# A change to a kernel

A Trainium2 kernel in raw Bass. Each change is traced through the code before it is run; then its result is given, and at the end why.

## The inputs

From the reference program:

~~~python
D_MODEL = 1024
BATCH = 1
SEQ = 256
DEPTH = 2
MEM_LEN = 256
MLA_HEADS = 8
MLA_NOPE = 64
MLA_ROPE = 32
MLA_V = 64
Q_LORA = 384
KV_LORA = 256
ROPE_THETA = 10000.0
Q_BLOCK = 128
HG_HEADS = 4
HG_KDIM = 128
HG_VDIM = 128
HG_CHUNK = 64
MEM_HEADS = 4
MEM_HDIM = 128
D_FF = 2816
N_BRANCH = 3
NORM_EPS = 1e-6
MLA_QK = MLA_NOPE + MLA_ROPE
HG_K = HG_HEADS * HG_KDIM
HG_V = HG_HEADS * HG_VDIM
MEM_W = MEM_HEADS * MEM_HDIM
IN_SPLITS = (Q_LORA, KV_LORA, MLA_ROPE, HG_K, HG_K, HG_V, HG_V, MEM_W, N_BRANCH * D_MODEL)
D_IN = sum(IN_SPLITS)
CHUNK = 64
MIX_WIDTH = D_MODEL
RWKV_HEADS = 8
RWKV_HEAD_DIM = 64
RWKV_WIDTH = RWKV_HEADS * RWKV_HEAD_DIM
DECAY_LORA = 64
ICL_LORA = 64
GATE_LORA = 128
RWKV_IN = 3 * RWKV_WIDTH + DECAY_LORA + ICL_LORA + GATE_LORA
RET_HEADS = 4
RET_QK_DIM = 64
RET_V_DIM = 128
RET_QK_WIDTH = RET_HEADS * RET_QK_DIM
RET_V_WIDTH = RET_HEADS * RET_V_DIM
RET_IN = 2 * RET_QK_WIDTH + 2 * RET_V_WIDTH
PROJ_WIDTH = RWKV_IN + RET_IN
LN_X_EPS = 64e-5
def setup_inputs(seed=0):
    out = dict(first_inputs(seed))
    for name, value in second_inputs(seed + 1).items():
        if name != "x":
            out[name + "_2"] = value
    return out
def setup_inputs(seed=0):
    import zlib
    import numpy as np
    out = dict(_drawn_inputs(seed))
    spreads = {}
    factors = {'q_lat_norm': 8.0,
     'kv_lat_norm': 6.675,
     'hg_out_norm': 3.937,
     'mem_norm': 8.0,
     'ffn2_norm': 2.922,
     'k_k_2': 3.215,
     'ln_x_b_2': 8.0}
    for name, (base, spread) in spreads.items():
        noise = np.random.default_rng([zlib.crc32(name.encode()), seed]).standard_normal(out[name].shape)
        drawn = base * np.exp(spread * noise) if base else spread * noise
        out[name] = __import__('jax').numpy.asarray(drawn.astype(out[name].dtype))
    for name, factor in factors.items():
        out[name] = (out[name] * factor).astype(out[name].dtype)
    return out
~~~

## The kernel

This version passes the check below. Parts that the changes do not touch are left out, as marked.

~~~python
from collections import deque
from contextlib import ExitStack
import numpy as np
import concourse.bass as bass
from concourse import mybir
ACT = mybir.ActivationFunctionType
ALU = mybir.AluOpType
AXX = mybir.AxisListType.X
F32 = mybir.dt.float32
F32R = mybir.dt.float32r
I32 = mybir.dt.int32
U8 = mybir.dt.uint8
T = 256
D = 1024
NX = 8
D_FF = 2816
NF = D_FF // 128
EPS = 1e-6
# ... lines 19 to 27 left out
SPLIT_SLOTS = 4
# ... lines 29 to 130 left out
def seed_pieces(phases):
    out, at, last = set(), 0, -SPLIT_SLOTS
    for i, ph in enumerate(phases):
# ... lines 134 to 143 left out
        for q in want:
            last = max(p + q, last + SPLIT_SLOTS)
# ... lines 146 to 198 left out
COL_INVF, COL_SIGN, COL_EPS, COL_ONE, COL_HALFNEG, COL_LNEPS, COL_NEG = range(7)
LEVELS = (1, 2, 4, 8, 16, 32, 64)
SPARE = 56 * T
# ... lines 202 to 208 left out
def constants():
# ... lines 210 to 254 left out
    row, col = i[:, None] % 64, np.arange(64)[None]
# ... lines 256 to 263 left out
def matmul(out, lhsT, rhs, start=True, stop=True, at=None):
    return lambda e: e.matmul(out, lhsT, rhs, start=start, stop=stop, skip_group_check=True, tile_position=at)
def transpose(out, a, ident):
    return lambda e: e.transpose(out, a, ident)
def activation(out, a, f, **kw):
    return lambda e: e.activation(out, a, f, **kw)
def tensor_tensor(out, a, b, op):
    return lambda e: e.tensor_tensor(out, a, b, op)
def tensor_scalar(out, a, s1, op0, s2=None, op1=None):
    if op1 is None:
        return lambda e: e.tensor_scalar(out, a, s1, None, op0)
    return lambda e: e.tensor_scalar(out, a, s1, s2, op0, op1)
def scalar_tensor_tensor(out, a, s, b, op0, op1):
    return lambda e: e.scalar_tensor_tensor(out, a, s, b, op0, op1)
# ... lines 278 to 281 left out
def memset(out, v):
    return lambda e: e.memset(out, v)
# ... lines 284 to 297 left out
class Queue:
    def __init__(self, sem):
        self.sem, self.count, self.todo = sem, 0, []
    def wait(self, other, count):
        if count:
            self.todo.append(lambda e: e.wait_ge(other.sem, count))
    def run(self, what):
        self.todo.append(what)
    def mark(self, what):
        self.count += 1
        self.todo.append(lambda e: what(e).then_inc(self.sem, 1))
        return self.count
# ... lines 310 to 322 left out
def area(k, at, *shape, dt=F32, rows=128):
    n = int(np.prod(shape))
    assert dt == U8 or at + n <= ARENA, (at, n)
    k.placed += 1
    a = k.nc.alloc_sbuf_tensor_at(f"area{k.placed}", [rows, n], dt, offset=k.arena + 4 * at)[:, :]
    if len(shape) == 1:
        return a
    names = "abcd"[:len(shape)]
    return a.rearrange(f"p ({' '.join(names)}) -> p {' '.join(names)}", **dict(zip(names, shape)))
# ... lines 332 to 337 left out
def const(k, name):
    a, b = CCOL[name]
    return k.c1[:, a:b]
def col(k, i):
    a = CCOL["cols"][0] + i
    return k.c1[:, a:a + 1]
# ... lines 344 to 365 left out
def start_weights(k, stream, seeds):
# ... lines 367 to 369 left out
    w.hi, w.lo = ([halves(nc, f"sb_{name}{i}", k.split_at[part, i], STEP if i == SEED_SLOT else 0)
                   for i in range(SPLIT_SLOTS + 1)] for part, name in enumerate(("whi", "wlo")))
# ... lines 372 to 374 left out
    w.slot, w.before, last, n = [], [], {}, 0
    for p in range(w.pieces):
        w.slot.append(SEED_SLOT if p in seeds else n % SPLIT_SLOTS)
        n += p not in seeds
        w.before.append(last.get(w.slot[p]))
        last[w.slot[p]] = p
# ... lines 381 to 398 left out
def split_hi(k, n):
# ... lines 400 to 403 left out
    w.hi_done[n] = k.act.mark(activation(w.hi[w.slot[n]], raw_piece(k, n), ACT.Copy))
# ... lines 405 to 413 left out
def split_ahead(k, p):
# ... lines 415 to 420 left out
    last = min(p + SPLIT_SLOTS - 2, len(w.hi_done) - 1)
    if last not in w.lo_done:
        split_lo(k, last)
# ... lines 424 to 441 left out
def gemm(k, out, xs, hi_ready=nothing, lo_ready=nothing, start=True, stop=True):
    pe, w = k.pe, k.w
    for i, (xh, xl) in enumerate(xs):
# ... lines 445 to 448 left out
        pe.run(matmul(out, wh, xh, start=start and i == 0, stop=False))
        lo_ready(i)
        pe.run(matmul(out, wh, xl, start=False, stop=False))
        if begins:
            pe.wait(k.dve, w.lo_done[p])
        last = i == len(xs) - 1
        end = matmul(out, wl, xh, start=False, stop=stop and last)
        if last or ends:
            count = pe.mark(end)
        else:
            pe.run(end)
# ... lines 460 to 462 left out
def gemm_rows(k, outs, xs, hi_ready=nothing, lo_ready=nothing):
    pe, w = k.pe, k.w
    for i, (xh, xl) in enumerate(xs):
# ... lines 466 to 471 left out
        last = i == len(xs) - 1
        for t, out in enumerate(outs):
            c = slice(128 * t, 128 * t + 128)
            pe.run(matmul(out, xh[:, c], wh, start=i == 0, stop=False))
            pe.run(matmul(out, xl[:, c], wh, start=False, stop=False))
            end = matmul(out, xh[:, c], wl, start=False, stop=last)
            if t == len(outs) - 1 and (last or ends):
                count = pe.mark(end)
            else:
                pe.run(end)
# ... lines 482 to 506 left out
def values(k, xs, dst, done, key, scale=None, hi_ready=nothing, lo_ready=nothing):
    us = [next_bank(k) for _ in range(2)]
    bs = [k.bank[u % 3] for u in us]
    def evacuate(count):
        k.act.wait(k.pe, count)
        for i, (u, b) in enumerate(zip(us, bs)):
            if scale is None:
                done[key] = k.act.mark(activation(dst[:, i, :], b[:, :], ACT.Copy))
            else:
                done[key] = k.act.mark(activation(dst[:, i, :], b[:, :], ACT.Copy, scale=scale[:, i:i + 1]))
# ... lines 517 to 522 left out
def preload(k, f):
    k.act.wait(k.act, k.preloaded)
    k.preloaded = k.act.mark(activation(k.scratch, const(k, "ones")[:, 0:2], f))
def scales(k, name, at=None):
    sc = State()
    if at is None:
        sc.ssq, sc.diag, sc.sq = (sbuf(k, f"{name}_{n}", [128, T])[:, :] for n in ("ssq", "diag", "sq"))
        sc.ms, sc.tm = (sbuf(k, f"{name}_{n}", [128, 2])[:, :] for n in ("ms", "tm"))
    else:
        sc.ssq, sc.diag, sc.sq = (area(k, at + T * i, T) for i in range(3))
        sc.ms, sc.tm = area(k, at + 3 * T, 2), area(k, at + 3 * T + 8, 2)
    sc.rs = sc.diag
    return sc
def square(k, sc, j, x):
    if j == 0:
        sc.ssq_done = k.pool.mark(tensor_tensor(sc.ssq, x, x, ALU.mult))
        return
    if j > 1:
        k.pool.wait(k.pool, sc.ssq_done)
    n = k.pool.mark(tensor_tensor(sc.sq, x, x, ALU.mult))
    k.pool.wait(k.pool, n)
    sc.ssq_done = k.pool.mark(tensor_tensor(sc.ssq, sc.ssq, sc.sq, ALU.add))
def in_halves(k, out, lhsT, rhs, start=True, stop=True):
# ... lines 546 to 562 stand in the diff
    sc.tm_done = pool.mark(tensor_tensor(sc.tm, sc.ms, col(k, COL_HALFNEG).to_broadcast([128, 2]), ALU.pow))
    dve.wait(pool, sc.tm_done)
    for i in range(2):
        sc.diag_done = dve.mark(tensor_scalar(sc.diag[:, 128 * i:128 * i + 128], const(k, "ident"),
                                              sc.tm[:, i:i + 1], ALU.mult))
def norm_spread(k, sc, b):
    k.pe.wait(k.dve, sc.diag_done)
# ... lines 570 to 575 stand in the diff
    k.xh_done[j] = k.act.mark(activation(xh, x, ACT.Copy, scale=g))
    def low():
        k.dve.wait(k.act, k.xh_done[j])
        k.xl_done[j] = k.dve.mark(scalar_tensor_tensor(xl, x, g, xh.bitcast(F32), ALU.mult, ALU.subtract))
    if defer:
        k.later.append(low)
    else:
        low()
def norm_next(k, j, gain, defer):
    if gain is None:
        return
    if gain[1] is not None:
        operand_tile(k, j, vec(k, gain[0], gain[1], j), defer)
    elif gain[2] is not None:
        two_norms_tile(k, j, gain, defer)
    else:
        final_tile(k, j, gain)
# ... lines 593 to 596 left out
    k.pool.wait(k.dve, k.x_done[j])
    square(k, k.sx, j, k.x[:, j, :])
def held_squares(k):
    act, pool, sx = k.act, k.pool, k.sx
    sq, added = [sx.sq, area(k, HELD, T)], {}
    for j in k.held:
        if j >= 2:
            act.wait(pool, added[j - 2])
        dst = sq[j % 2] if j else sx.ssq
        n = act.mark(activation(dst, k.x[:, j, :], ACT.Square))
        added[j] = 0
        if j:
            pool.wait(act, n)
            pool.wait(pool, added[j - 1])
            added[j] = sx.ssq_done = pool.mark(tensor_tensor(sx.ssq, sx.ssq, dst, ALU.add))
    k.held = []
def final_tile(k, j, gain):
    act, pool, sx = k.act, k.pool, k.sx
    if j == 0:
        k.last = State()
        k.last.sq, k.last.added = [sx.sq, area(k, SPARE, T)], {}
    sq, added, x = k.last.sq[j % 2], k.last.added, k.x[:, j, :]
    act.wait(k.dve, k.x_done[j])
    if j >= 2:
        act.wait(pool, added[j - 2])
    n = act.mark(activation(sx.ssq if j == 0 else sq, x, ACT.Square))
    k.x_done[j] = act.mark(activation(x, x, ACT.Copy, scale=vec(k, gain[0], None, j)))
    if j == NX - 1:
        k.last.more = (sq, n)
        return
    pool.wait(act, n)
    if j:
        pool.wait(pool, added[j - 1])
# ... lines 630 to 655 stand in the diff
    act.wait(dve, f.gain_done)
    operand_tile(k, j, f.gain[:, j:j + 1], defer)
    if j >= 2:
        act.wait(pool, f.sums[j - 2])
    dst = f.ssq if j == 0 else f.sq[j % 2]
    n = act.mark(activation(dst, k.x[:, j, :], ACT.Square, scale=vec(k, first, None, j)))
    pool.wait(act, n)
    if j:
        pool.wait(pool, f.sums[j - 1])
# ... lines 665 to 694 stand in the diff
        k.x_done[j] = dve.mark(scalar_tensor_tensor(x, x, vec(k, f.name, None, j), f.rs, ALU.mult, ALU.mult))
    for j in range(NX):
        k.later.append(lambda j=j: tile(j))
    k.two = None
def x_operands(k):
    return [(k.xh[:, j, :], k.xl[:, j, :]) for j in range(NX)]
def xh_ready(k):
    return lambda i: k.pe.wait(k.act, k.xh_done[i])
def xl_ready(k):
    return lambda i: k.pe.wait(k.dve, k.xl_done[i])
def by_scales(k, dst, b, n):
    rs = k.sx.rs.unsqueeze(1).to_broadcast([128, n, T])
    return k.dve.mark(tensor_tensor(dst, b[:, 0:n * T].rearrange("p (n t) -> p n t", n=n), rs, ALU.mult))
def opening(k, b, between):
    pe, w, X = k.pe, k.w, x_operands(k)
    low = []
    for half in range(2):
# ... lines 712 to 719 left out
        for i, (_, wh, _, _, _) in enumerate(tiles):
            if half == 0:
                pe.wait(k.act, k.xh_done[i])
            pe.run(matmul(out, wh, X[i][0], start=half == 0 and i == 0, stop=False))
        pe.wait(k.dve, w.lo_done[p])
        for i, (_, _, wl, _, _) in enumerate(tiles):
            pe.run(matmul(out, wl, X[i][0], start=False, stop=False))
        low.append((out, tiles))
    for half, (out, tiles) in enumerate(low):
        for i, (p, wh, _, _, _) in enumerate(tiles):
            if half == 0:
                pe.wait(k.dve, k.xl_done[i])
            what = matmul(out, wh, X[i][1], start=False, stop=i == NX - 1)
            if i < NX - 1:
                pe.run(what)
# ... lines 735 to 739 left out
def ffn(k, next_gain, between):
# ... lines 741 to 753 left out
    def evacuate(i):
        dve.wait(act, k.sx.rs_done)
# ... lines 756 to 764 left out
    def hidden_hi(i):
        act.wait(dve, h_done[i])
        hi_done[i] = act.mark(activation(hh[:, i, :], ht[i % 3], ACT.Copy))
    def hidden_lo(i):
        dve.wait(act, hi_done[i])
        lo_done[i] = dve.mark(remainder(hl[:, i, :], ht[i % 3], hh[:, i, :]))
    for i in range(NF + 2 + lag):
        p = i - lag
        if i < NF:
            us[i] = next_bank(k)
            b = k.bank[us[i] % 3]
            if i == 0 and whole:
                up[i] = opening(k, b, lambda: held_squares(k))
            elif i == 0:
# ... lines 779 to 786 stand in the diff
            hidden_hi(p - 2)
# ... lines 788 to 794 stand in the diff
            gate(p - 1)
        if i in between:
            between[i]()
    H = [(hh[:, i, :], hl[:, i, :]) for i in range(NF)]
    residual(k, H, 0.5, next_gain, lambda i: pe.wait(act, hi_done[i]), lambda i: pe.wait(dve, lo_done[i]))
def residual(k, xs, scale, next_gain, hi_ready, lo_ready, ahead=None, place=None):
    group, parts = ahead or (1, (len(xs),))
    held, done = place, {}
    place = dict(held or {})
    def first():
# ... lines 805 to 814 left out
    def product(j):
        if j == 0:
            first()
        if j >= group:
            u = next_bank(k)
            place[j] = (u, k.bank[u % 3][:, 0:T])
            done[j] = gemm(k, place[j][1], xs)
        return max(done[i] for i in done if place[i][0] == place[j][0])
    for j in range(NX):
        n = product(j)
        (u, b), x = place[j], k.x[:, j, :]
        k.dve.wait(k.pe, n)
# ... lines 827 to 832 stand in the diff
    k.m1 = area(k, STATE, 8, 128, dt=U8)
    at = STATE + 256
    k.cos, k.sin = area(k, at, T), area(k, at + T, T)
    at += 2 * T
    k.memn = area(k, at, NX, T)
    at += NX * T
    k.lnlb, k.neg_lnlb, k.omlb = (area(k, at + 8 * i, 8) for i in range(3))
    at = SPARE
    pos = area(k, at, T, dt=I32)
    ang, turns, rest = (area(k, at + T * (1 + i), T) for i in range(3))
    masks = area(k, at + 4 * T, 1024)
    sc = scales(k, "mem", at + 8 * T)
# ... lines 845 to 847 left out
    def load():
# ... lines 849 to 851 left out
    def angles():
# ... lines 853 to 857 left out
        k.angles = dve.mark(tensor_scalar(ang, ang, col(k, COL_INVF), ALU.mult))
    def whole_turns():
        dve.wait(dve, k.angles)
        n = dve.mark(tensor_scalar(turns, ang, 1.0 / (2 * np.pi), ALU.mult, 1.5 * 2 ** 23, ALU.add))
        dve.wait(dve, n)
        k.angles = dve.mark(tensor_scalar(turns, turns, 1.5 * 2 ** 23, ALU.subtract))
    def less_turns():
        c1 = 6.28125
        c2 = round((2 * np.pi - c1) * 2 ** 21) / 2 ** 21
        src = ang
        for part in (c1, c2, 2 * np.pi - c1 - c2):
            dve.wait(dve, k.angles)
            k.angles = dve.mark(scalar_tensor_tensor(rest, turns, -part, src, ALU.mult, ALU.add))
            src = rest
    def sines():
        dve.wait(dve, k.angles)
        n = dve.mark(tensor_scalar(rest, rest, 3.1415925, ALU.min, -3.1415925, ALU.max))
        act.wait(dve, n)
        act.run(activation(k.sin, rest, ACT.Sin))
        k.sines = act.mark(activation(k.cos, rest, ACT.Sin, scale=0.5))
    def rotary():
        dve.wait(act, k.sines)
        dve.run(tensor_scalar(k.sin, k.sin, col(k, COL_SIGN), ALU.mult))
        n = dve.mark(tensor_tensor(k.cos, k.cos, k.cos, ALU.mult))
        dve.wait(dve, n)
        k.rope_done = dve.mark(tensor_scalar(k.cos, k.cos, -2.0, ALU.mult, 1.0, ALU.add))
# ... lines 884 to 886 left out
    def bounds():
        n = dve.mark(tensor_tensor(mx, b0, b1, ALU.max))
        dve.wait(dve, n)
        dve.run(tensor_tensor(e0, b0, mx, ALU.subtract))
        n = dve.mark(tensor_tensor(e1, b1, mx, ALU.subtract))
        act.wait(dve, n)
        act.run(activation(e0, e0, ACT.Exp))
        k.bound_exps = act.mark(activation(e1, e1, ACT.Exp))
    def bounds_share():
        dve.wait(act, k.bound_exps)
        n = dve.mark(tensor_tensor(tot, e0, e1, ALU.add))
        dve.wait(dve, n)
        n = dve.mark(reciprocal(inv, tot))
        dve.wait(dve, n)
        dve.run(tensor_tensor(p0, e0, inv, ALU.mult))
        n = dve.mark(tensor_tensor(p1, e1, inv, ALU.mult))
        dve.wait(dve, n)
        n = dve.mark(tensor_tensor(p1, p0, p1, ALU.add))
        dve.run(tensor_tensor(lb[:, 0:4], p0, p0, ALU.subtract))
        dve.wait(dve, n)
        n = dve.mark(tensor_tensor(lb[:, 4:8], p1, p0, ALU.subtract))
        dve.wait(dve, n)
        dve.run(tensor_scalar(k.omlb, lb, -1.0, ALU.mult, 1.0, ALU.add))
        n = dve.mark(tensor_scalar(k.neg_lnlb, lb, 0.0, ALU.is_le, -MASKED, ALU.mult))
        dve.wait(dve, n)
        n = dve.mark(tensor_scalar(lb, lb, 1e-10, ALU.max))
        act.wait(dve, n)
        k.bound_logs = act.mark(activation(lb, lb, ACT.Ln))
    def bounds_end():
        dve.wait(act, k.bound_logs)
        n = dve.mark(tensor_tensor(k.neg_lnlb, k.neg_lnlb, lb, ALU.subtract))
        dve.wait(dve, n)
        k.lb_done = dve.mark(tensor_scalar(lb, k.neg_lnlb, -1.0, ALU.mult))
    def memory_squares():
        pool.wait(slot, k.prelude_in)
        for j in range(NX):
            square(k, sc, j, k.memn[:, j, :])
    def memory_scaled(js):
# ... lines 925 to 932 stand in the diff
    k.gh_done, k.gl_done = [0] * NX, [0] * NX
    k.memory = [(gh[:, j, :], gl[:, j, :]) for j in range(NX)]
    def tile(j):
        g, a = vec(k, "mem_norm", l, j), k.memn[:, j, :]
        k.act.wait(k.dve, k.memn_done)
        k.gh_done[j] = k.act.mark(activation(gh[:, j, :], a, ACT.Copy, scale=g))
        k.dve.wait(k.act, k.gh_done[j])
        k.gl_done[j] = k.dve.mark(scalar_tensor_tensor(gl[:, j, :], a, g, gh[:, j, :].bitcast(F32), ALU.mult,
                                                       ALU.subtract))
    for j in range(NX):
        k.later.append(lambda j=j: tile(j))
def mix1(k, l, next_gain):
# ... lines 945 to 973 left out
    def two(name, dst, i, hi_ready=nothing, lo_ready=nothing):
        def evacuate(u, b, count):
            dve.wait(pe, count)
            done[name, i] = by_scales(k, dst, b, 2)
            k.emptied[u] = (dve, done[name, i])
        pair(k, X, evacuate, hi_ready, lo_ready)
    def tiles_of(name, a, i):
        return lambda: two(name, a[:, i:i + 2, :], i)
    flush_later(k)
    memory_keys(k, m, 0, True)
    norm_sums(k, k.sx, k.bank[3])
    memory_keys(k, m, 2, False)
    norm_spread(k, k.sx, k.bank[3])
    values(k, k.memory, m.vm, done, "vm")
    two("z", m.z[:, 0:2, :], 0, xh_ready(k), xl_ready(k))
    dve.wait(act, k.sx.rs_done)
    two("z", m.z[:, 2:4, :], 2)
    two("hq", m.hq[:, 0:2, :], 0)
    gates, hg = recurrence(k, m, l)
    gates[0]()
    two("lat", m.lat[:, 0:2, :], 0)
    two("lat", m.lat[:, 2:4, :], 2)
    two("lat", m.lat[:, 4:6, :], 4)
    gates[1]()
    two("hq", m.hq[:, 2:4, :], 2)
    latents_start(k, m)
    two("hg", m.hg[:, 0:2, :], 0)
    latents_sums(k, m)
    gates[2]()
    two("hg", m.hg[:, 2:4, :], 2)
    latents_norm(k, m, l)
    values(k, X, m.vh, done, "vh", k.sx.tm)
    heads_project(k, m)
    for i in (0, 2):
        k.fillers.append(lambda i=i: two("mq", m.mq[:, i:i + 2, :], i))
    for i in range(12):
        k.fillers.append(lambda i=i: two("gate", m.gates[i], 2 * i))
# ... lines 1011 to 1015 left out
    merge(k, m, next_gain)
def memory_keys(k, m, i, first):
    act, pe = k.act, k.pe
    def evacuate(u, b, count):
        act.wait(pe, count)
        m.done["km"] = act.mark(activation(flat(m.km[:, i:i + 2, :]), b[:, :], ACT.Copy))
        k.emptied[u] = (act, m.done["km"])
    if first:
# ... lines 1024 to 1026 left out
def latents_start(k, m):
# ... lines 1028 to 1033 left out
    dve.run(tensor_tensor(t1[r, :], m.lat[r, 5, :], k.cos[r, :], ALU.mult))
# ... lines 1035 to 1038 left out
    n = dve.mark(tensor_tensor(t1[r, :], t1[r, :], sh[r, :], ALU.add))
    act.wait(dve, n)
    m.k_rot_done = act.mark(activation(m.kh[r, :, :], t1[r, :].unsqueeze(1).to_broadcast([32, 8, T]), ACT.Copy))
def latents_sums(k, m):
    pe, dve, pool = k.pe, k.dve, k.pool
    b = k.bank[5]
    one = const(k, "ones")[:, 0:2]
    pe.wait(k.act, m.lsq_done)
    for i, (k0, k1) in enumerate(((0, 3), (3, 5))):
        for t in range(2):
            for j in range(k0, k1):
                n = in_halves(k, b[:, 4 * i + 2 * t:4 * i + 2 * t + 2], m.lsq[:, j, 128 * t:128 * t + 128], one,
                              start=j == k0, stop=j == k1 - 1)
    dve.wait(pe, n)
    dve.run(tensor_scalar(m.lat_ms[:, 0:2], b[:, 0:4:2], 1.0 / 384, ALU.mult, EPS, ALU.add))
    n = dve.mark(tensor_scalar(m.lat_ms[:, 2:4], b[:, 4:8:2], 1.0 / 256, ALU.mult, EPS, ALU.add))
    pool.wait(dve, n)
    n = pool.mark(tensor_tensor(m.lat_tm, m.lat_ms, col(k, COL_HALFNEG).to_broadcast([128, 4]), ALU.pow))
    dve.wait(pool, n)
    for i in range(4):
        m.lat_diag_done = dve.mark(tensor_scalar(m.lat_diag[:, 128 * i:128 * i + 128], const(k, "ident"),
                                                 m.lat_tm[:, i:i + 1], ALU.mult))
def latents_norm(k, m, l):
# ... lines 1062 to 1064 left out
    n = pe.mark(matmul(b[:, :], const(k, "ones"), m.lat_diag))
    act.wait(pe, n)
    n = act.mark(activation(m.lat_rs, b[:, :], ACT.Copy))
# ... lines 1068 to 1072 left out
    def high():
        act.wait(dve, n)
        m.lat_hi_done = act.mark(activation(m.lat_hi, m.lat[:, 0:5, :], ACT.Copy))
# ... lines 1076 to 1079 left out
def heads_project(k, m):
# ... lines 1081 to 1083 left out
    def heads(dst, i, name):
        def evacuate(u, b, count):
            src = b[:, :].rearrange("p (n t) -> p n t", n=2)
            act.wait(pe, count)
            act.run(activation(dst[0:64, 4 * i:4 * i + 4:2, :], src[0:64], ACT.Copy))
            m.done[name] = act.mark(activation(dst[0:64, 4 * i + 1:4 * i + 4:2, :], src[64:128], ACT.Copy))
# ... lines 1090 to 1098 left out
    def rope(u, b, count):
        src = b[:, :].rearrange("p (n t) -> p n t", n=2)
        wide = lambda a: a.unsqueeze(1).to_broadcast([128, 2, T])
        dve.wait(pe, count)
        dve.run(tensor_tensor(t1, src, wide(k.cos), ALU.mult))
        n = dve.mark(swap_halves(sh, src))
# ... lines 1105 to 1108 left out
        for j in range(4):
            r = slice(32 * j, 32 * j + 32)
            m.done["qr"] = dve.mark(tensor_tensor(m.qh[64:96, j:8:4, :], t1[r], sh[r], ALU.add))
# ... lines 1112 to 1117 left out
def attend(k, m, hg):
    pe, act, dve = k.pe, k.act, k.dve
    S, R, V = k.bank[5], k.bank[6], k.bank[7]
    causal, ident = const(k, "causal"), const(k, "ident")
# ... lines 1122 to 1124 left out
    def scores(s):
# ... lines 1126 to 1130 left out
        if s < 8:
            for q, (a, z) in enumerate(parts):
# ... lines 1133 to 1141 left out
    def exponentials(s, n):
        p, c = m.p[s % 2], slice(2 * s, 2 * s + 2)
        dve.wait(pe, n)
        if s < 8:
            if s >= 2:
                dve.wait(pe, turned[s - 2])
            for q, (a, z) in enumerate(parts):
                n = dve.mark(add_and_max(p[:, a:z], S[:, a:z], causal[:, 128 * (1 - q):256], m.mx[:, 2 * s + q:2 * s + q + 1]))
            read[s] = (dve, n)
            scale, spans, src = 96.0 ** -0.5, parts, p
        else:
            n = dve.mark(reduce_max(m.mx[:, c], S[:, :].rearrange("p (q k) -> p q k", q=2)))
            scale, spans, src = 128.0 ** -0.5, ((0, T), (T, 2 * T)), S
        dve.wait(dve, n)
        n = dve.mark(tensor_scalar(m.nb[:, c], m.mx[:, c], -scale, ALU.mult))
# ... lines 1157 to 1159 left out
        for q, (a, z) in enumerate(spans):
            i = 2 * s + q
            summed[s] = act.mark(activation(p[:, a:z], src[:, a:z], ACT.Exp, scale=scale, bias=m.nb[:, i:i + 1],
# ... lines 1163 to 1165 left out
    def normalise(s):
# ... lines 1167 to 1170 left out
        for q, (a, z) in enumerate(parts if s < 8 else ((0, T), (T, 2 * T))):
            i = 2 * s + q
            ready[s] = dve.mark(tensor_scalar(p[:, a:z], p[:, a:z], m.rc[:, i:i + 1], ALU.mult))
    def turn(s):
# ... lines 1175 to 1178 left out
        if s < 8:
            for c in range(3):
                turned[s] = pe.mark(transpose(R[:, 128 * c:128 * c + 128], p[:, 128 * c:128 * c + 128], ident))
# ... lines 1182 to 1237 left out
def recurrence(k, m, l):
    pe, act, dve, pool = k.pe, k.act, k.dve, k.pool
    z, zp, zm, e1, e2, hq, hg, aa = m.z, m.zp, m.zm, m.e1, m.e2, m.hq, m.hg, m.aa
    H = k.bank[3:5]
    one = col(k, COL_ONE)
    lb = 4 * l
    w = State()
    def logarithms():
        pool.wait(dve, m.done["z", 2])
        act.wait(dve, m.done["z", 2])
        pool.run(tensor_scalar(flat(zp), flat(z), 0.0, ALU.max))
        w.clipped = pool.mark(tensor_scalar(flat(zm), flat(z), 0.0, ALU.min))
        act.run(activation(flat(e1), flat(z), ACT.Abs))
        for h in range(4):
            n2 = act.mark(activation(e2[:, h, :], z[:, h, :], ACT.Abs, bias=k.neg_lnlb[:, lb + h:lb + h + 1]))
        def exponentials():
            act.wait(act, n2)
            act.run(activation(flat(e1), flat(e1), ACT.Exp, scale=-1.0))
            w.exps = act.mark(activation(flat(e2), flat(e2), ACT.Exp, scale=-1.0))
        def logs():
            act.wait(act, w.exps)
            act.run(activation(flat(e1), flat(e1), ACT.Ln, bias=one))
            w.logs = act.mark(activation(flat(e2), flat(e2), ACT.Ln, bias=one))
        def lowered():
            dve.wait(pool, w.clipped)
            dve.wait(act, n2)
            for h in range(4):
                w.lowered = dve.mark(tensor_scalar(z[:, h, :], zp[:, h, :], -1.0, ALU.mult,
                                                   k.lnlb[:, lb + h:lb + h + 1], ALU.add))
        k.later.extend((exponentials, logs, lowered))
# ... lines 1268 to 1294 left out
        a, bank = m.qk[n % 2], H[n % 2]
# ... lines 1296 to 1304 left out
    def keep(n):
        B = 1 << n
        dve.wait(pe, product[n])
        for t in range(2):
            src = H[n % 2][:, 256 * t:256 * t + 256].rearrange("p (h n b) -> p h n b", h=4, b=B)
            dst = aa[:, :, 2 * t, :].rearrange("p h (n b) -> p h n b", b=2 * B)[:, :, :, B:2 * B]
# ... lines 1311 to 1320 left out
    def keep_diagonal():
        kept[-1] = []
        mask = k.m1[:, 7, :].unsqueeze(1).to_broadcast([128, 4, 128])
        for t in range(2):
            dve.wait(pe, product[-1, t])
            src = H[t][:, :].rearrange("p (h t) -> p h t", h=4)
            kept[-1].append(dve.mark(copy_predicated(aa[:, :, 2 * t, :], mask, src)))
    def level(n):
        B = 1 << n
# ... lines 1330 to 1361 left out
    def level_products(n):
        a = m.qk[n % 2]
        if n == 0:
            pe.wait(pool, w.first)
# ... lines 1366 to 1372 left out
    def across():
        act.wait(dve, m.done["hg", 2])
        w.gate_silu = act.mark(activation(flat(hg), flat(hg), ACT.Silu))
        dve.wait(pe, w.last)
        w.aa_done = dve.mark(tensor_copy(aa[:, :, 1, :], H[1][:, :].rearrange("p (h t) -> p h t", h=4)))
    o, sq, rs = zm, e1, e2
    half = lambda a, i: flat(a[:, 2 * i:2 * i + 2, :])
    summed, squared, gated, sums = {}, {}, {}, {}
# ... lines 1381 to 1401 left out
    def norm():
        for i in range(2):
            act.wait(pe, sums[i])
# ... lines 1405 to 1421 left out
def merge(k, m, next_gain):
# ... lines 1423 to 1486 left out
    residual(k, M, 1.0, next_gain, lambda i: pe.wait(act, hi_done[i]), lambda i: pe.wait(dve, lo_done[i]),
# ... lines 1488 to 1496 left out
def mix2(k, l, next_gain):
# ... lines 1498 to 1518 left out
    m.y, m.sq, m.rs = (area(k, (40 + 4 * i) * T, 4, T) for i in range(3))
# ... lines 1520 to 1533 left out
    residual(k, xs, 1.0, next_gain, lambda i: pe.wait(act, m.out_hi[i]), lambda i: pe.wait(dve, m.out_lo[i]),
             AHEAD2, m.place)
def plain(k, m, key, dst, free=None):
# ... lines 1537 to 1594 left out
def rwkv_prepare(k, m, l):
# ... lines 1596 to 1607 left out
    def two(name, dst, i, mu, hi_ready=nothing, lo_ready=nothing):
        def evacuate(u, b, count):
# ... lines 1610 to 1612 left out
            dve.wait(act, k.sx.rs_done)
# ... lines 1614 to 1641 left out
    before = pe.count
# ... lines 1643 to 1645 left out
    first, k.unsettled = k.unsettled, None
# ... lines 1647 to 1659 left out
    for part, name in enumerate("wag"):
        for i in range(2):
# ... lines 1662 to 1669 left out
            else:
                dst, bias = (lw, "w0") if name == "w" else (bt, "a0")
                for j in range(2):
                    low[name] = act.mark(activation(dst[:, 2 * i + j, :], b[:, T * j:T * j + T], ACT.Sigmoid,
                                                    bias=v2(bias, 2 * i + j)))
            m.freed[u] = (act, low[name])
    def decays():
        dve.wait(act, low["w"])
        for j in range(4):
            sums = dve.mark(running_sum(gc[:, j, :], const2(k, "reset"), lw[:, j, :]))
        act.wait(dve, sums)
        w.decay = act.mark(activation(flat(eg), flat(gc), ACT.Exp, scale=-step))
        pool.wait(dve, sums)
        n = pool.mark(tensor_tensor(flat(lw), flat(gc), flat(lw), ALU.subtract))
        act.wait(pool, n)
        act.run(activation(flat(lw), flat(lw), ACT.Exp, scale=-step))
# ... lines 1686 to 1806 left out
def rwkv_by_token(k, bank, tt, src, dst, center=False):
# ... lines 1808 to 1816 left out
def rwkv_products(k, m, name, i, unit=False):
# ... lines 1818 to 1820 left out
    dst, c, key = (m.rb, slice(0, 64), "bt") if name == "rb" else (m.rk, slice(64, 128), "kt")
# ... lines 1822 to 1827 left out
def rwkv_inverse(k, m):
# ... lines 1829 to 1832 left out
    x_done, t_done, w_done, a_done = {}, {}, {}, {}
# ... lines 1834 to 1856 left out
    for n in range(1, 6):
        for h in range(2):
            pe.wait(dve, x_done[h])
# ... lines 1860 to 1889 left out
    m.x_done = x_done[1]
def rwkv_chunks(k, m):
# ... lines 1892 to 1897 left out
    pe.wait(dve, max(m.x_done, done["rb"]))
    for i in range(4):
# ... lines 1900 to 1902 left out
        read[i] = act.mark(activation(m.qp[:, groups(i), :], fours(b), ACT.Copy))
# ... lines 1904 to 1906 left out
    for i in range(4):
# ... lines 1908 to 1911 left out
        if i < 3:
            h_done[i] = dve.mark(tensor_tensor(m.h[:, groups(i), :], fours(b)[:, :, 64:128],
                                               m.rk[:, groups(i), 64:128], ALU.add))
        g_done[i] = dve.mark(tensor_tensor(m.rk[:, groups(i), 0:64], fours(b)[:, :, 0:64], m.rk[:, groups(i), 0:64],
                                           ALU.add))
        m.freed[b] = (dve, g_done[i])
    pe.wait(act, done["a_tm"])
    for i in range(1, 4):
# ... lines 1920 to 1922 left out
        if i < 3:
            m_done[i] = dve.mark(tensor_tensor(m.m1[:, groups(i), :], fours(b)[:, :, 64:128],
                                               m.re[:, groups(i), 64:128], ALU.add))
        r_done[i] = dve.mark(tensor_tensor(m.rc[:, groups(i), :], fours(b)[:, :, 0:64], m.re[:, groups(i), 0:64],
                                           ALU.add))
# ... lines 1928 to 1936 left out
    def squares(h, bank, n):
        half = lambda a: a[:, :, 128 * h:128 * h + 128].rearrange("p j (i c) -> p i j c", c=64)
        src = bank[:, :].rearrange("p (i j c) -> p i j c", j=4, c=64)
        act.wait(pe, n)
        m.squared[h] = act.mark(activation(half(m.sq), src, ACT.Square))
        dve.wait(act, m.squared[h])
        dve.wait(k.pool, done["bv"])
        m.gated = dve.mark(tensor_tensor(half(m.y), src, half(m.gg), ALU.mult))
# ... lines 1945 to 1947 left out
    for i in range(3):
# ... lines 1949 to 1959 left out
        s_done = act.mark(activation(flat(m.st[i]), b[:, 0:256], ACT.Copy))
        k.emptied[u] = (act, s_done)
        if i == 0:
            preload(k, ACT.Ln)
# ... lines 1964 to 1982 left out
def rwkv_norm(k, m, h):
# ... lines 1984 to 1986 left out
    n = pe.mark(matmul(k.bank[b][:, :], const(k, "pair_ones"), m.sq[:, :, 128 * h:128 * h + 128]))
    act.wait(pe, n)
    m.logs = act.mark(activation(m.rs[:, :, 128 * h:128 * h + 128], broad(k, b), ACT.Ln, scale=1.0 / 64,
                                 bias=col(k, COL_LNEPS)))
    m.freed[b] = (act, m.logs)
def rwkv_out(k, m):
    act, dve = k.act, k.dve
    y, rs = m.y, m.rs
    m.out_hi, m.out_lo = {}, {}
    added = {}
    def high(j):
        act.wait(dve, added[j])
        m.out_hi[j] = act.mark(activation(m.y_hi[:, j, :], y[:, j, :], ACT.Copy))
# ... lines 2000 to 2004 left out
    for j in range(4):
        root = act.mark(activation(rs[:, j, :], rs[:, j, :], ACT.Exp, scale=-0.5))
# ... lines 2007 to 2009 left out
        n = dve.mark(tensor_tensor(y[:, j, :], y[:, j, :], rs[:, j, :], ALU.mult))
        dve.wait(dve, n)
        added[j] = dve.mark(tensor_tensor(y[:, j, :], y[:, j, :], m.bv[:, j, :], ALU.add))
# ... lines 2013 to 2020 left out
def retention(k, m):
    pe, act, dve, pool = k.pe, k.act, k.dve, k.pool
    done = m.done
    rot, sr, o, sq, rs = m.rot, m.sr, m.ro, m.rsq, m.rrs
# ... lines 2025 to 2028 left out
    def scores(h):
# ... lines 2030 to 2032 left out
        def product():
            pe.wait(dve, m.rotated)
            for j, (c0, c1) in enumerate(((0, 256), (256, 384))):
# ... lines 2036 to 2047 left out
    def values_of(i):
# ... lines 2049 to 2051 left out
        def product():
            pe.wait(act, done["rv"])
            pe.wait(dve, w.scores[2 * i + 1])
            for h in (2 * i, 2 * i + 1):
                s, v = T * (h % 2), slice(128 * h, 128 * h + 128)
                pe.run(matmul(bk[:, s:s + T], m.rv[:, 0, v], sr[:, h, 0:T], stop=False))
                n = pe.mark(matmul(bk[:, s + 128:s + T], m.rv[:, 1, v], sr[:, h, T:384], start=False))
            return n
        def evacuate(count):
# ... lines 2061 to 2065 left out
            if i:
                preload(k, ACT.Ln)
        unit(k, product, evacuate)
    def norm(i):
# ... lines 2070 to 2072 left out
        def product():
            pe.wait(act, w.summed[i])
            return pe.mark(matmul(bk[:, :], const(k, "ones"), sq[:, span]))
        def evacuate(count):
            act.wait(pe, count)
            n = act.mark(activation(rs[:, span], bk[:, :], ACT.Ln, scale=1.0 / 128, bias=col(k, COL_EPS)))
# ... lines 2079 to 2082 left out
            w.root = act.mark(activation(rs, rs, ACT.Exp, scale=-0.5))
        unit(k, product, evacuate)
    def finish():
        dve.wait(act, w.root)
        dve.wait(dve, w.gated[1])
        for h in range(2):
            c = slice(512 * h, 512 * h + 512)
            n = dve.mark(tensor_tensor(o[:, c], o[:, c], rs[:, c], ALU.mult))
            act.wait(dve, n)
            m.ret_hi_done = act.mark(activation(flat(m.ret_hi)[:, c], o[:, c], ACT.Copy))
# ... lines 2093 to 2098 left out
    def first():
# ... lines 2100 to 2105 left out
    return [first] + [step(scores, h) for h in (1, 2, 3)] + [step(values_of, i) for i in range(2)] + [
        norms]
def retention_out(k, m, j):
# ... lines 2109 to 2115 left out
    def evacuate(count):
        x = k.x[:, j, :]
        dve.wait(pe, count)
        k.x_done[j] = dve.mark(tensor_tensor(x, b[:, 0:T], x, ALU.add))
        k.emptied[u] = (dve, k.x_done[j])
# ... lines 2121 to 2127 left out
def gains(phases):
    names = {"f1": "ffn1_norm", "mix": "mix_norm", "f2": "ffn2_norm"}
# ... lines 2130 to 2133 left out
        out.append(("final_norm" + s, None, out[-1] if out else None) if p.endswith("norm") else
                   (names[p[2:]] + s, int(p[1])))
    return out[::-1]
def warm_up(k):
    zeros = area(k, (2 * NF + 9) * T, T)
    k.pe.wait(k.dve, k.dve.mark(memset(zeros, 0.0)))
    for i in range(WARM):
        k.pe.mark(matmul(k.bank[7][:, 0:T], zeros[:, 0:128], zeros))
# ... lines 2142 to 2150 stand in the diff
        n = k.sp.dma(slot, k.x[:, 2 * i:2 * i + 2, :], k.io["x"][:, 2 * i:2 * i + 2, :])
        for q in (k.act, k.dve, k.pool):
            q.wait(slot, n)
        if i == 0:
            load_piece(k, 0)
        for j in (2 * i, 2 * i + 1):
            norm_next(k, j, gain, True)
        if i == 0:
# ... lines 2159 to 2169 left out
def constants_ready(k):
    if k.constants:
        for q in (k.pe, k.act, k.dve, k.pool):
            q.wait(*k.constants)
        k.constants = None
def store(k):
    slot = new_slot(k, "stored")
    for j in range(0, NX, 2):
        k.sp.wait(k.dve, k.x_done[j + 1])
        n = k.sp.dma(slot, k.io["out"][:, j:j + 2, :], k.x[:, j:j + 2, :])
    k.sp.wait(slot, n)
def program(nc, io, phases=PHASES):
    with ExitStack() as ctx:
# ... lines 2183 to 2185 left out
        k.two, k.preloaded, k.hold, k.held = None, 0, True, []
        k.sp, k.pe, k.act, k.dve, k.pool = (Queue(ctx.enter_context(nc.semaphore(f"done_{n}")))
                                            for n in ("sp", "pe", "act", "dve", "pool"))
        k.psum = ctx.enter_context(nc.psum_tensor("bank", [128, 8, 512], F32))
        k.bank = [k.psum[:, i, :] for i in range(8)]
        k.x, k.vecs, k.c1 = sbuf(k, "x", [128, NX, T]), sbuf(k, "vecs", [128, NV]), sbuf(k, "c1", [128, NC1])
        k.sx, k.scratch = scales(k, "x"), sbuf(k, "scratch", [128, 2])[:, :]
# ... lines 2193 to 2195 left out
        k.xh, k.xl = (area(k, (XH + NX * i) * T, NX, T, dt=F32R) for i in range(2))
        k.x_done, k.xh_done, k.xl_done = [0] * NX, [0] * NX, [0] * NX
# ... lines 2198 to 2203 left out
        if any(p in ("A0mix", "A1mix") for p in phases):
            steps = prelude1(k)
            if not phases[0].endswith(("f1", "f2")):
                constants_ready(k)
# ... lines 2208 to 2211 left out
        for i, p in enumerate(phases):
            between = {}
            if p in ("A0f1", "A0f2", "A1f1") and steps:
                between.update({1 + j: step for j, step in enumerate(steps)})
# ... lines 2216 to 2265 left out
def kernel(**inputs):
# ... lines 2267 to 2271 left out
    io["out"] = nc.dram_tensor("out", (128, NX, T), F32, kind="ExternalOutput").ap()
# ... lines 2273 to 2275 left out
    return np.ascontiguousarray(y.transpose(2, 1, 0)).reshape(1, T, D)
~~~

## The check

Each version is built for the chip and then run in the instruction-level simulator with its race detector on. The run must end, and the outputs must be finite and agree with the reference within bounds. A version can fail by a data race, a semaphore race, a deadlock, NaN or inf, wrong values, a read of memory that it has not written, or a refusal by the build. The simulator fills memory that was never written with NaN and refuses most reads of bytes that still belong to an earlier tile.

## Change 1, to the kernel above

~~~diff
--- before.py
+++ after.py
@@ -546,17 +546,13 @@
     for e in range(2):
         n = k.pe.mark(matmul(out[half_of(e)], lhsT[:, half_of(e)], rhs, start=start, stop=stop))
     return n
-def norm_sums(k, sc, b, more=None):
+def norm_sums(k, sc, b):
     pe, dve, pool = k.pe, k.dve, k.pool
     constants_ready(k)
     one = const(k, "ones")[:, 0:2]
     pe.wait(pool, sc.ssq_done)
-    in_halves(k, b[:, 0:2], sc.ssq[:, 0:128], one, stop=not more)
-    n = in_halves(k, b[:, 2:4], sc.ssq[:, 128:256], one, start=not more, stop=not more)
-    if more:
-        pe.wait(k.act, more[1])
-        in_halves(k, b[:, 0:2], more[0][:, 0:128], one, start=False)
-        n = in_halves(k, b[:, 2:4], more[0][:, 128:256], one, start=False)
+    in_halves(k, b[:, 0:2], sc.ssq[:, 0:128], one)
+    n = in_halves(k, b[:, 2:4], sc.ssq[:, 128:256], one)
     dve.wait(pe, n)
     n = dve.mark(tensor_scalar(sc.ms, b[:, 0:4:2], 1.0 / D, ALU.mult, EPS, ALU.add))
     pool.wait(dve, n)
@@ -570,6 +566,21 @@
     n = k.pe.mark(matmul(b[:, T:2 * T], const(k, "ones"), sc.diag))
     k.act.wait(k.pe, n)
     sc.rs_done = k.act.mark(activation(sc.rs, b[:, T:2 * T], ACT.Copy))
+def norm_wide(k, sc, b, more=None):
+    pe, act = k.pe, k.act
+    constants_ready(k)
+    ones = const(k, "ones")
+    pe.wait(k.pool, sc.ssq_done)
+    n = pe.mark(matmul(b[:, 0:T], ones, sc.ssq, stop=not more))
+    if more:
+        pe.wait(act, more[1])
+        n = pe.mark(matmul(b[:, 0:T], ones, more[0], start=False))
+    act.wait(pe, n)
+    sc.rs_done = inverse_root(k, sc.rs, b[:, 0:T], scale=1.0 / D, bias=col(k, COL_EPS))
+def inverse_root(k, dst, src, **kw):
+    n = k.act.mark(activation(dst, src, ACT.Ln, **kw))
+    k.act.wait(k.act, n)
+    return k.act.mark(activation(dst, dst, ACT.Exp, scale=-0.5))
 def operand_tile(k, j, g, defer):
     x, xh, xl = k.x[:, j, :], k.xh[:, j, :], k.xl[:, j, :]
     k.act.wait(k.dve, k.x_done[j])
@@ -630,26 +641,22 @@
         sx.ssq_done = pool.mark(tensor_tensor(sx.ssq, sx.ssq, sq, ALU.add))
     added[j] = sx.ssq_done if j else 0
 def final(k):
-    pe, dve, b = k.pe, k.dve, k.bank[3]
-    norm_sums(k, k.sx, b, k.last.more)
-    pe.wait(dve, k.sx.diag_done)
-    n = pe.mark(matmul(b[:, T:2 * T], const(k, "ones"), k.sx.diag))
-    dve.wait(k.act, k.x_done[NX - 1])
-    dve.wait(pe, n)
+    dve, sx = k.dve, k.sx
+    norm_wide(k, sx, k.bank[3], k.last.more)
+    dve.wait(k.act, max(k.x_done[NX - 1], sx.rs_done))
     for j in range(0, NX, 2):
         x = k.x[:, j:j + 2, :]
         k.x_done[j] = k.x_done[j + 1] = dve.mark(tensor_tensor(
-            x, x, b[:, T:2 * T].unsqueeze(1).to_broadcast([128, 2, T]), ALU.mult))
+            x, x, sx.rs.unsqueeze(1).to_broadcast([128, 2, T]), ALU.mult))
 def two_norms_tile(k, j, gain, defer):
     act, dve, pool = k.act, k.dve, k.pool
     first, then = gain[0], gain[2]
     if j == 0:
         f = k.two = State()
-        f.ssq, f.diag = area(k, SPARE, T), area(k, SPARE + T, T)
+        f.ssq, f.rs = area(k, SPARE, T), area(k, SPARE + T, T)
         f.sq = [area(k, SPARE + (2 + i) * T, T) for i in range(2)]
-        f.gain, f.tm = area(k, SPARE + 4 * T, NX), area(k, SPARE + 4 * T + 8, 4)
-        f.ms = area(k, SPARE + 4 * T + 16, 4)
-        f.rs, f.name, f.sums = f.diag, first, {}
+        f.gain = area(k, SPARE + 4 * T, NX)
+        f.name, f.sums = first, {}
         f.gain_done = dve.mark(tensor_tensor(f.gain, vec(k, first, None, 0, NX), vec(k, then[0], then[1], 0, NX),
                                              ALU.mult))
     f = k.two
@@ -665,30 +672,19 @@
         f.sums[j] = pool.mark(tensor_tensor(f.ssq, f.ssq, dst, ALU.add))
     else:
         f.sums[j] = 0
-def two_norms_sums(k, b):
-    pe, dve, pool, f = k.pe, k.dve, k.pool, k.two
-    one = const(k, "ones")[:, 0:2]
-    pe.wait(pool, max(k.sx.ssq_done, f.sums[NX - 1]))
-    for i, a in enumerate((k.sx.ssq, f.ssq)):
-        for t in range(2):
-            n = in_halves(k, b[:, 4 * i + 2 * t:4 * i + 2 * t + 2], a[:, 128 * t:128 * t + 128], one)
+def two_norms_wide(k, b):
+    pe, act, dve, f, sx = k.pe, k.act, k.dve, k.two, k.sx
+    pe.wait(k.pool, max(sx.ssq_done, f.sums[NX - 1]))
+    for i, a in enumerate((sx.ssq, f.ssq)):
+        n = pe.mark(matmul(b[:, T * i:T * i + T], const(k, "ones"), a))
     dve.wait(pe, n)
-    dve.run(tensor_scalar(f.ms[:, 0:2], b[:, 0:4:2], 1.0 / D, ALU.mult, EPS, ALU.add))
-    n = dve.mark(tensor_scalar(f.ms[:, 2:4], b[:, 4:8:2], 1.0 / D, ALU.mult))
-    dve.wait(dve, n)
-    n = dve.mark(scalar_tensor_tensor(f.ms[:, 2:4], f.ms[:, 0:2], EPS, f.ms[:, 2:4], ALU.mult, ALU.add))
-    pool.wait(dve, n)
-    n = pool.mark(tensor_tensor(f.tm, f.ms, col(k, COL_HALFNEG).to_broadcast([128, 4]), ALU.pow))
-    dve.wait(pool, n)
-    ident = const(k, "ident")
-    for diag, c in ((k.sx.diag, 2), (f.diag, 0)):
-        for i in range(2):
-            n = dve.mark(tensor_scalar(diag[:, 128 * i:128 * i + 128], ident, f.tm[:, c + i:c + i + 1], ALU.mult))
-    k.sx.diag_done = f.diag_done = n
-def two_norms_spread(k, b):
-    act, dve, f = k.act, k.dve, k.two
-    norm_spread(k, k.sx, b)
-    norm_spread(k, f, k.bank[4])
+    m = dve.mark(tensor_scalar(sx.rs, b[:, 0:T], EPS / D, ALU.mult, EPS * EPS, ALU.add))
+    dve.wait(dve, m)
+    m = dve.mark(scalar_tensor_tensor(sx.rs, b[:, T:2 * T], 1.0 / D, sx.rs, ALU.mult, ALU.add))
+    act.wait(pe, n)
+    f.rs_done = inverse_root(k, f.rs, b[:, 0:T], scale=1.0 / D, bias=col(k, COL_EPS))
+    act.wait(dve, m)
+    sx.rs_done = inverse_root(k, sx.rs, sx.rs)
     def tile(j):
         dve.wait(act, f.rs_done)
         x = k.x[:, j, :]
@@ -779,8 +775,6 @@
                 gemm(k, b[:, 0:T], X, xh_ready(k), xl_ready(k))
             else:
                 gemm(k, b[:, 0:T], X)
-        if p == 1:
-            two_norms_spread(k, k.bank[3]) if k.two else norm_spread(k, k.sx, k.bank[3])
         if 1 <= p <= NF:
             evacuate(p - 1)
         if p >= 2:
@@ -788,7 +782,7 @@
         if i < NF and not (whole and i == 0):
             up[i] = gemm(k, b[:, T:2 * T], X)
         if p == 0:
-            two_norms_sums(k, k.bank[3]) if k.two else norm_sums(k, k.sx, k.bank[3])
+            two_norms_wide(k, k.bank[3]) if k.two else norm_wide(k, k.sx, k.bank[3])
         if p >= 2:
             hidden_lo(p - 2)
         if 1 <= p <= NF:
@@ -827,6 +821,8 @@
         k.x_done[j] = k.dve.mark(scalar_tensor_tensor(x, b, scale, x, ALU.mult, ALU.add))
         k.emptied[u] = (k.dve, k.x_done[j])
         norm_next(k, j, next_gain, defer=j < NX - 1)
+        if j == 4 and next_gain and not next_gain[0].startswith("mix"):
+            preload(k, ACT.Ln)
     flush_later(k)
 def prelude1(k):
     pe, act, dve, pool = k.pe, k.act, k.dve, k.pool
@@ -925,8 +921,10 @@
         dve.wait(act, sc.rs_done)
         for j in js:
             k.memn_done = dve.mark(tensor_tensor(k.memn[:, j, :], k.memn[:, j, :], sc.rs, ALU.mult))
-    return [load, bounds, memory_squares, angles, whole_turns, less_turns, sines, bounds_share, rotary, bounds_end,
-            lambda: norm_sums(k, sc, k.bank[4]), lambda: norm_spread(k, sc, k.bank[4]),
+    def logarithms():
+        bounds_share()
+        norm_wide(k, sc, k.bank[4])
+    return [load, bounds, memory_squares, angles, whole_turns, less_turns, sines, logarithms, rotary, bounds_end,
             lambda: memory_scaled(range(4)), lambda: memory_scaled(range(4, NX))]
 def memory_operands(k, l):
     gh, gl = area(k, GH, NX, T, dt=F32R), area(k, GH + NX * T, NX, T, dt=F32R)
@@ -2142,9 +2140,9 @@
 def start(k, gain):
     slots = [new_slot(k, f"in_x{i}") for i in range(NX // 2)]
     given, consts = new_slot(k, "in_vecs"), new_slot(k, "in_c1")
-    n = k.dve.mark(memset(k.sx.tm, 0.0))
+    n = k.dve.mark(memset(k.sx.tm, 1.0))
     k.act.wait(k.dve, n)
-    k.act.mark(activation(k.sx.ms, k.sx.tm, ACT.Copy))
+    k.act.mark(activation(k.sx.ms, k.sx.tm, ACT.Ln))
     for q in (k.act, k.dve, k.pool):
         q.wait(given, k.sp.dma(given, k.vecs[:, :], k.io["vecs"]) if q is k.act else given.count)
     for i, slot in enumerate(slots):
~~~

### Trace

1. The hunks, in order.
   - `norm_sums` loses `more`; it still uses `sc.ms`, `sc.tm`, `sc.diag`.
   - New `norm_wide` and `inverse_root`: a `[128,128]` ones matmul into `b[:,0:T]`, then ACT Ln and Exp into `sc.rs`, which is `sc.diag`.
   - `final` uses `norm_wide` on bank 3; DVE scales x from SBUF `sx.rs`.
   - `two_norms_tile`: `f.rs` at `SPARE+T`; `f.diag`, `f.tm` and `f.ms` are dropped.
   - `two_norms_wide` replaces the two-norm sums and spread: bank 3 holds both halves, and bank 4 is dropped.
   - `ffn`: the call at `p == 1` goes; the one at `p == 0` changes.
   - `residual`: `preload(k, ACT.Ln)` at j = 4.
   - `prelude1`: step `logarithms`, bank 4.
   - `start`: memset 1.0 and Ln in place of 0.0 and Copy.

2. `norm_sums` without `more`. Its printed remaining caller is `mix1`: `norm_sums(k, k.sx, k.bank[3])`. `sx.tm`, which `values(k, X, m.vh, done, "vh", k.sx.tm)` reads, is therefore still written there. `final` was the printed caller with a fourth argument and has moved. Closed.

3. `norm_wide`, shapes and bank. Ones is `[128,128]` and `sc.ssq` is `[128,256]`, so the output is 256 fp32 = 1024 bytes, half a 2 KiB bank. Every output partition receives the column sum, so the full-width `rs` needs no diagonal. With `more`, the first product has `start=True, stop=False` and the second `start=False`, same columns, so it adds. `bias=col(k, COL_EPS)` and ones come from c1, and `constants_ready(k)` makes PE and ACT wait first. Closed.

4. Does the new ACT write of `sx.rs` overtake a DVE reader from the previous phase? The chain is `pe.wait(k.pool, sc.ssq_done)`, and Pool's squares followed `k.pool.wait(k.dve, k.x_done[j])`. The DVE count for `x_done` includes earlier marked `by_scales` reads. On the held path the square is on ACT, after tiles that already depend on the residual. In the first phase there is no earlier reader. Within `inverse_root`, `k.act.wait(k.act, n)` separates Ln from Exp. Closed.

5. `final`. `k.last.more = (sq, n)` holds tile 7's square; `pe.wait(act, more[1])` precedes its matmul. Tiles 0..6 are in `sx.ssq`. `dve.wait(k.act, max(k.x_done[NX - 1], sx.rs_done))` covers the ACT-scaled x tiles and the Exp. Nothing on DVE reads bank 3 here; ACT alone reads it after PE. Closed.

6. `two_norms_wide`, arithmetic. Let S0 be the sum of x² and S1 the sum of (x·g)². The old second variance was S1/D + EPS·(S0/D + EPS). The new lines give S0·EPS/D + EPS², then S1/D plus that. `f.rs` is (S0/D + EPS)^-0.5. Both agree. The two matmuls both start groups in bank 3, columns 0..255 and 256..511; neither accumulates later, so the cleared bits of the first do no harm, and its data stays. Each DVE instruction has one PSUM tensor: the second takes `b[:, T:2 * T]` from PSUM and `sx.rs` from SBUF. Legal.

7. `two_norms_wide`, order between the readers of bank 3. With n the count of the second matmul:
   - DVE: `dve.wait(pe, n)`, then `tensor_scalar(sx.rs, b[:, 0:T], ...)`, wait m, then `scalar_tensor_tensor(sx.rs, b[:, T:2 * T], ...)`.
   - ACT: `act.wait(pe, n)`, then Ln of `b[:, 0:T]` inside `f.rs_done = inverse_root(k, f.rs, b[:, 0:T], ...)`.
   
   Is there a wait between these? `act.wait(dve, m)` stands after `f.rs_done = inverse_root(...)`, so it holds only the second root. DVE waits on nothing of ACT until `tile(j)`. Both engines become free at the same PE count n and read 128 partitions of bank 3.

8. Do two reads matter? The Trainium skill's page "PSUM — Partial Sum Buffer" says that two engines on one bank and quadrant at once raise a collision, ScalarE read against VectorE read included, at the same bytes or at disjoint columns. Here both operands cover all four quadrants. The kernel's own `squares` in `rwkv_chunks` has `dve.wait(act, m.squared[h])` before DVE reads the `src` that ACT just read. The removed code had DVE read bank 3 for its sums, then ACT read bank 3 only after diagonals and a PE matmul, and its other spread used bank 4. So the overlap is new, and no line orders it.

9. Is this path taken? `gains` gives `("final_norm" + s, None, out[-1] if out else None)`; a norm phase followed by another gives a third field, and `norm_next` then calls `two_norms_tile`, setting `k.two`. The inputs hold two chained programs, and `ffn` tests `k.two`. The phase list is left out, but the printed branches point to one such place.

10. `ffn` order. At p = 0 `norm_wide` is queued; at p = 1 `evacuate(0)` begins with `dve.wait(act, k.sx.rs_done)`, set by then. `f.rs` at `SPARE+T` is first written by ACT Ln before `tile` reads it under `dve.wait(act, f.rs_done)`. `f.rs` ends at SPARE+2T, where `f.sq[0]` begins. Closed.

11. `residual` preload. Ln of ones is 0, written to `k.scratch` after `k.act.wait(k.act, k.preloaded)`. `next_gain and` guards None. Closed.

12. `prelude1`. `logarithms` runs after `memory_squares` and `bounds`, so `sc.ssq_done` and `k.bound_exps` exist; `memory_scaled` waits on `sc.rs_done`. `sc.rs` lies at SPARE+9T, beyond the masks at SPARE+4T to +8T. Only ACT reads bank 4 in this step. Closed.

13. `start`. Ln(1.0) = 0 is finite, under the same DVE wait. Closed.

14. Weighing. Every single-norm path closes, and the two-norm arithmetic is sound. The open place is bank 3 in `two_norms_wide`: ACT's Ln and DVE's two reads, released by the same PE count, with `act.wait(dve, m)` too late. The forecast is a PSUM bank conflict there; the remaining doubt is whether the detector reports reads against reads.

Verdict before the run: it fails with a data race (chance of passing: 32 in 100).

### Result

The version failed with a data race.

~~~text
PsumBankConflict: PSUM bank conflict (core 0): Activation READ(bank) and the earlier DVE READ(bank) both use PSUM bank 3, partitions 0-31, and nothing orders them: the earlier instruction is DVE instruction #1305 and engine Activation is only synchronized with DVE instructions through #1302.
Prior Instruction I-31405 : DVE TensorScalarPtr wait:S[done_pe]>=1134 out=[dt.float32@sb_x_diag_set:[[256, 128], [1, 256]]] in=[dt.float32@bank_set+1536:[[4096, 128], [1, 256]], 0.0000000009765625, 0.000000000001] op0=AluOpType.mult reverse0=False op1=AluOpType.add reverse1=False apply_transpose=False is_tensor_scalar_addr=False is_scalar_tensor_tensor=False is_tensor_tensor_scan=False negate_second_output=False  update:S[done_dve]++1
Current Instruction I-26626 : ACT Activation wait:S[done_pe]>=1134 out=[dt.float32@area200_261_set:[[256, 128], [1, 256]]] in=[dt.float32@bank_set+1536:[[4096, 128], [1, 256]], dt.float32@sb_c1_set+770:[[776, 128], [1, 1]], 0.0009765625, 0] func=ActivationFunctionType.Ln  update:S[done_act]++1
~~~

## Trying a fix

Step 7 found it: DVE #1305 is the `tensor_scalar` read of `b[:, 0:T]`, the Activation line is the Ln into `f.rs`, both released at `done_pe` 1134. ACT is ordered with DVE only through #1302, because `act.wait(dve, m)` follows that Ln and must precede it.

~~~diff
--- before.py
+++ after.py
@@ -683,6 +683,6 @@
     m = dve.mark(scalar_tensor_tensor(sx.rs, b[:, T:2 * T], 1.0 / D, sx.rs, ALU.mult, ALU.add))
     act.wait(pe, n)
+    act.wait(dve, m)
     f.rs_done = inverse_root(k, f.rs, b[:, 0:T], scale=1.0 / D, bias=col(k, COL_EPS))
-    act.wait(dve, m)
     sx.rs_done = inverse_root(k, sx.rs, sx.rs)
     def tile(j):
~~~

At its second assignment `m` counts the `scalar_tensor_tensor`, the later of the two DVE reads of bank 3, so the moved wait orders both before ACT's Ln. DVE awaits nothing of ACT between them, so no cycle arises, and no count or buffer changes. The arithmetic stays as traced. What remains is a second fault that the first one hid, likely in a left-out user of `sx.tm` or of the spare area. Chance of passing: 87 in 100.

The patched version passed the check.

The run confirms that the moved wait ends the reported conflict; the patched version was not run on a chip. The patch cures the fault: ACT's Ln now follows both DVE reads of bank 3. It gives up only the overlap of the first root with those reads, and `act.wait(pe, n)` is left in place though now redundant. The printed lines show no second place to mend. No run tested the other hunks alone.

## Why change 1 failed

The rule, from the message and from the skill's PSUM page, is that two engines may not touch one bank in the same 32-partition quadrant unordered, even to read. Before the change, diagonals and a PE matmul stood between the DVE and ACT reads of bank 3.

A chip would be exposed too: the page reports ScalarE-read with VectorE-read raising the collision, with mostly wrong data read, when they overlap. This kernel on a chip: not run.

The trace in hindsight. The forecast of the trace was right. Steps 7 and 8 decided it, and both hold. Step 9 was partly a guess, since the phase list is left out ("the printed branches point to one such place"); the message settles that the two-norm path runs. Step 14's doubt, whether reads against reads are reported, is settled by the message. Step 4 also leaned on left-out readers of `sx.rs`; the patched version bears it out for the simulator. In the failing version the second DVE read, of `b[:, T:2 * T]`, is unordered with the Ln as well, though the message names the first.

To carry over. When a change lets ScalarE and VectorE both read one PSUM bank after the same matmul, look for a wait, direct or through other engines, that orders the two readers, since read against read on one bank and quadrant is a conflict, and see that it precedes the later engine's first read of that bank. The same holds where one of the accesses is a write, by TensorE too; different banks, or different quadrants of one bank, need no such order.
